# A change to a kernel

A Trainium2 kernel in raw Bass. Each change is traced through the code before it is run; then its result is given, and at the end why.

## The inputs

From the reference program:

~~~python
D_MODEL = 1024
BATCH = 1
SEQ = 512
DEPTH = 1
DEC_BATCH = 8
DEC_SEQ = 1
PAST_LEN = 4096
PAGE_SIZE = 128
MLSTM_HEADS = 4
MLSTM_WIDTH = D_MODEL
MLSTM_HEAD_DIM = MLSTM_WIDTH // MLSTM_HEADS
CHUNK = 128
S5_WIDTH = D_MODEL // 2
S5_GROUP = 16
S5_GROUPS = S5_WIDTH // S5_GROUP
S5_STATE = 64
D_FF = -(-(8 * D_MODEL) // (3 * 256)) * 256
P_TOTAL = 4 * MLSTM_WIDTH + 2 * MLSTM_HEADS + S5_WIDTH + 2 * D_MODEL
EPS = 1e-6
kernel_name = "mlstm_s5_gated_hybrid_step"
~~~

The reference program's inputs, by name, type and shape:

~~~text
x_prompt: float32 [1, 512, 1024]
x_sample: float32 [8, 1, 1024]
state_mlstm_C: float32 [1, 8, 4, 256, 256]
state_mlstm_n: float32 [1, 8, 4, 256]
state_mlstm_m: float32 [1, 8, 4]
state_s5_re: float32 [1, 8, 32, 64]
state_s5_im: float32 [1, 8, 32, 64]
norm_mix_g: float32 [1, 1024]
w_in: float32 [1, 1024, 6664]
b_in: float32 [1, 6664]
mlstm_norm_g: float32 [1, 1024]
w_a: float32 [1, 1024, 1024]
s5_A_re: float32 [1, 32, 64]
s5_A_im: float32 [1, 32, 64]
s5_log_dt: float32 [1, 32]
s5_B_re: float32 [1, 32, 64, 16]
s5_B_im: float32 [1, 32, 64, 16]
s5_C_re: float32 [1, 32, 16, 64]
s5_C_im: float32 [1, 32, 16, 64]
s5_D: float32 [1, 512]
w_glu: float32 [1, 512, 512]
b_glu: float32 [1, 512]
w_b: float32 [1, 512, 1024]
w_out: float32 [1, 1024, 1024]
norm_ffn_g: float32 [1, 1024]
w_ff1: float32 [1, 1024, 2816]
w_ff3: float32 [1, 1024, 2816]
w_ff2: float32 [1, 2816, 1024]
norm_final_g: float32 [1024]
~~~

## The kernel

This version passes the check below. Parts that the changes do not touch are left out, as marked.

~~~python
from contextlib import ExitStack
import concourse.bass as bass
from concourse import mybir
F32 = mybir.dt.float32
F32R = mybir.dt.float32r
ALU = mybir.AluOpType
ACT = mybir.ActivationFunctionType
P = 128
D = 1024
KC = D // P
SEQ, NS = 512, 8
T = SEQ + NS
HALVES = ((0, 256), (256, 264))
H, DH = 4, 256
NE = DH // P
SC = SEQ // P
F_TILES = 22
L = 8
NB = SEQ // L
LEVELS = 6
PAIRS = 4
NCOL = 1 + NB + NS
U = 1024
RING = 3
EPS = 1e-6
N_GATES = 0
N_MIX = 1
PER_HEAD = 9
N_GLU = N_MIX + PER_HEAD * H
N_MERGE = N_GLU + 2
PER_MERGE = 4
N_OUT = N_MERGE + PER_MERGE * KC
N_FF = N_OUT + KC
N_DOWN = N_FF + 2 * F_TILES
DOWN_CUT = (0, 8, 15, 22)
N_UNITS = N_DOWN + 3 * KC
# ... lines 37 to 47 left out
for _name, _n in (("b_re", 1024), ("b_im", 1024), ("c_re", 512), ("c_im", 512),
                  ("s0", 256), ("n0", 64), ("ident", 128), ("m0", 8), ("b_gate", 2), ("hp", H * 10)):
# ... lines 50 to 55 stand in the diff
    def plus(self, k):
        return At(self.static + k, self.coef, self.i)
    def val(self, scale=1, add=0):
        v = self.static * scale + add
        return v if self.i is None else self.coef * scale * self.i + v
    def slot(self):
        return self.static % RING
    def visits(self):
        return At(self.static // RING, self.coef // RING, self.i)
def steps(eng, count, per_step, body, first_unit, loops=None, peel=0):
    loops = (count - peel) // body if loops is None else loops
    for s in range(peel):
        yield At(s), At(first_unit + per_step * s)
    with eng.Fori(0, loops) as i:
        for s in range(peel, peel + body):
            yield At(s, body, i), At(first_unit + per_step * s, per_step * body, i)
    for s in range(peel + loops * body, count):
        yield At(s), At(first_unit + per_step * s)
class Order:
    def __init__(self, eng, sem):
        self.eng, self.sem, self.n, self.base, self.coef, self.i = eng, sem, 0, 0, 0, None
# ... lines 77 to 81 left out
    def add(self, ins):
        ins.then_inc(self.sem, 1)
        self.n += 1
    def settle(self):
        self.eng.wait_ge(self.sem, self.n if self.i is None else self.coef * self.i + self.n)
    def do(self, ins):
        self.add(ins)
        self.settle()
# ... lines 90 to 96 stand in the diff
            return ctx.enter_context(nc.semaphore(name))
        cursor = [-(-nc.sbuf_base // 64) * 64]
        def sb(name, shape, dt=F32, at=None, pad=0):
            n = 4
            for d in shape[1:]:
                n *= d
            if at is not None:
                assert at + n <= nc.sbuf_usable_end
                return nc.alloc_sbuf_tensor_at(name, shape, dt, offset=at)
            t = nc.alloc_sbuf_tensor_at(name, shape, dt, offset=cursor[0])
            cursor[0] += -(-(n + pad) // 64) * 64
            return t
        raw = [sb(f"raw{s}", [P, U]) for s in range(RING)]
# ... lines 110 to 112 left out
        eps = sb("eps", [P, 1])
        half_pi = sb("half_pi", [P, 1])
        gb = sb("gains_biases", [P, 44])
        g_mix, g_ffn, g_fin, b_merge, b_glu = gb[:, 0:8], gb[:, 8:16], gb[:, 16:24], gb[:, 24:40], gb[:, 40:44]
        cur_b = sb("cur_b", [P, 2])
        junk_a = sb("unused_a", [P, 1])
        junk_p = sb("unused_p", [P, 64])
        junk_d = sb("unused_d", [P, 24])
        HH = sb("h_high", [P, KC, T], F32R)
        HL = sb("h_low", [P, KC, T], F32R)
        YS = sb("s5_out", [P, 4, T])
# ... lines 124 to 131 left out
        at_ba = cursor[0]
        BA = sb("b_abar", [P, 2, L, P])
# ... lines 134 to 139 stand in the diff
        vS = sb("v_samples", [P, DH], pad=1536)
        s5p = sb("s5_prompt_out", [P, 2, 16])
        at_wt = cursor[0]
# ... lines 143 to 146 left out
        at_kt = cursor[0]
# ... lines 148 to 152 left out
        HO = sb("head_h", [P, NE, T])
# ... lines 154 to 160 left out
        at_cs = cursor[0]
        CS = sb("c_samples", [P, NS, NE, DH])
        at_vb = cursor[0]
# ... lines 164 to 178 left out
        s0 = smv("s0").rearrange("p (c g b) -> p c g b", c=2, b=NS)
        n0 = smv("n0").rearrange("p (h d b) -> p h d b", h=H, d=NE)
# ... lines 181 to 189 left out
        tb = [sb(f"bbar_tmp{k}", [P, 512], at=at_ba + 2048 * k) for k in range(4)]
        tb2 = [sb(f"bbar_tmp_b{k}", [P, 512], at=at_vb + 2048 * k) for k in range(4)]
# ... lines 192 to 202 stand in the diff
        assert at_small + 2 * 4 * KC * T <= at_ba
        at_late = cursor[0] = at_kt + 4 * 4 * T
        assert at_small + 4 * KC * T <= at_ba
        HAL = sb("heads_low", [P, KC, T], F32R)
# ... lines 207 to 215 stand in the diff
        at_tmp = -(-at_tmp // 64) * 64
        ff_a = [sb(f"ff_a{k}", [P, T], at=at_tmp + 2112 * k) for k in range(2)]
# ... lines 218 to 222 left out
        xacc = sb("x_sq_sum", [P, T], at=at_kt - 2112 * 3)
        assert at_tmp + 2112 * 9 <= at_wt
# ... lines 225 to 230 stand in the diff
        w_hi, w_lo = sem("w_hi"), sem("w_lo")
        unit_done = sem("unit_done")
# ... lines 233 to 240 left out
        u_ready, k0_ready, k1_ready, q0_ready, q1_ready = (sem(n) for n in ("u_ready", "k0_ready", "k1_ready", "q0_ready", "q1_ready"))
# ... lines 242 to 245 left out
        x_used = sem("x_used")
        scanned = sem("scanned")
# ... lines 248 to 251 left out
        num_done, den_abs, h_ready, qn_ready = sem("num_done"), sem("den_abs"), sem("h_ready"), sem("qn_ready")
        kt_done, ks_ready, c_done, co_ready = sem("kt_done"), sem("ks_ready"), sem("c_done"), sem("co_ready")
        y_done, y_raw, ys_ready = sem("y_done"), sem("y_raw"), sem("ys_ready")
        c_in, vs_out, vb_spread, c_scaled, c_new = sem("c_in"), sem("vs_out"), sem("vb_spread"), sem("c_scaled"), sem("c_new")
        smp_done, r_ready, t_done, hs_ready, s5s_ready = sem("smp_done"), sem("r_ready"), sem("t_done"), sem("hs_ready"), sem("s5s_ready")
        hq_ready, rms_done = sem("hq_ready"), sem("rms_done")
        rms_root, ha_ready = sem("rms_root"), sem("ha_ready")
        cs_out, co_out, ha_out = sem("cs_out"), sem("co_out"), sem("ha_out")
        stores_done = sem("stores_done")
# ... lines 261 to 268 stand in the diff
        x2_ready, xsq2, x2_added, fin_root, y_ready, y_out = (sem(n) for n in ("x2_ready", "xsq2", "x2_added", "fin_root", "y_ready", "y_out"))
        block = ctx.enter_context(nc.Block())
        def bcast(ap, axis, shape):
            return ap.unsqueeze(axis).broadcast_to(shape)
        @block.sync
# ... lines 274 to 284 stand in the diff
        @block.scalar
        def _(act):
            def copy(out, in_, **kw):
                return act.activation(out, in_, ACT.Copy, **kw)
            def high(n):
                act.wait_ge(w_in[n.slot()], n.visits().val(16, 16))
                copy(WH[n.slot()][:], raw[n.slot()][:]).then_inc(w_hi, 1)
            def after(n):
                act.wait_ge(unit_done, n.val(1, 1))
                high(n.plus(RING))
# ... lines 295 to 300 left out
            for k in range(KC):
# ... lines 302 to 305 left out
                if k == 1:
# ... lines 307 to 309 left out
                    act.activation(tp[5][:], tp[3][:], ACT.Sin, bias=half_pi[:, 0:1], scale=-1.0).then_inc(s5_trig, 1)
# ... lines 311 to 315 left out
            act.activation(rx[:, 0:256], G[:, B, 0:256], ACT.Sqrt, bias=eps[:, 0:1], scale=1.0 / D).then_inc(rx_root, 1)
            act.activation(rx[:, 256:T], G[:, B + 1, 0:264], ACT.Sqrt, bias=eps[:, 0:1], scale=1.0 / D).then_inc(rx_root, 1)
            for k in range(KC):
                act.wait_ge(xg_ready, k + 1)
                copy(HH[:, k, :], xg[k % 2][:]).then_inc(hh_ready, 1)
# ... lines 321 to 324 left out
            act.activation(gt[4][:], gt[3][:], ACT.Ln, bias=1.0).then_inc(fln, 1)
# ... lines 326 to 330 left out
            act.activation(r24[:], r24[:], ACT.Exp).then_inc(r24_ready, 1)
            after(At(N_MIX + 3))
# ... lines 333 to 345 stand in the diff
                act.wait_ge(y_raw, h + 1)
                act.activation(YS[:, h, :], YS[:, h, :], ACT.Gelu_apprx_tanh).then_inc(ys_ready, 1)
            def body(h):
                n = At(N_MIX + PER_HEAD * h)
# ... lines 350 to 361 left out
                else:
                    act.wait_ge(ha_ready, h)
                    act.wait_ge(mb_in, 16 * h)
                act.activation(emt[:], MB[:, 1, :], ACT.Exp, scale=-1.0)
                for j in range(SC):
                    last = act.activation(Wt[:, j, P * j:SEQ], MB[:, 0, P * j:SEQ], ACT.Exp,
                                          bias=par_of(h, "acol")[:, j:j + 1], scale=-1.0)
# ... lines 369 to 385 left out
                if h >= 1:
                    act.wait_ge(scanned, h)
# ... lines 388 to 394 left out
                act.wait_ge(unit_done, n.val(1, 9))
                act.activation(oS[:, 1, 0:256], G[:, A, 0:256], ACT.Sigmoid, bias=par_of(h, "bias")[:, 6:7])
                act.activation(oS[:, 1, 256:T], G[:, A + 1, 0:264], ACT.Sigmoid, bias=par_of(h, "bias")[:, 6:7]).then_inc(o1_ready, 1)
# ... lines 398 to 407 left out
                last.then_inc(x_used, 1)
                act.wait_ge(c_done, h + 1)
                if h >= 1:
                    act.wait_ge(co_out, 16 * h)
                for d in range(NE):
                    last = copy(CO[:, d, :], G[:, A + d, 0:DH + 1])
# ... lines 414 to 428 stand in the diff
                if h < H - 1:
# ... lines 430 to 466 stand in the diff
                act.wait_ge(fsq_added, m.val(1, 1))
                act.activation(fsq[0][:], X1[:, bass.ds(m.val(), 1), :].squeeze(1), ACT.Square).then_inc(fsq_ready, 1)
                act.wait_ge(xs_ready, m.val(1, 1))
                copy(HH[:, bass.ds(m.val(), 1), :], xs[0][:].unsqueeze(1)).then_inc(xfh_ready, 1)
            act.wait_ge(fsq_summed, 1)
            act.activation(fr[:, 0:256], Q[:, 2, 0:256], ACT.Sqrt, bias=eps[:, 0:1], scale=1.0 / D)
            act.activation(fr[:, 256:T], Q[:, 3, 0:264], ACT.Sqrt, bias=eps[:, 0:1], scale=1.0 / D).then_inc(fr_root, 1)
            for f, n in steps(act, F_TILES, 2, 3, N_FF):
# ... lines 475 to 479 left out
                copy(HIDH[:, bass.ds(f.val(), 1), :], ff_b[0][:].unsqueeze(1)).then_inc(hidh_ready, 1)
            for m, n in steps(act, KC, 3, 2, N_DOWN, loops=3):
# ... lines 482 to 486 left out
                act.activation(fsq[0][:], X1[:, bass.ds(m.val(), 1), :].squeeze(1), ACT.Square).then_inc(xsq2, 1)
            act.wait_ge(fsq_summed, 2)
            act.activation(fr[:, 0:256], Q[:, 2, 0:256], ACT.Sqrt, bias=eps[:, 0:1], scale=1.0 / D)
            act.activation(fr[:, 256:T], Q[:, 3, 0:264], ACT.Sqrt, bias=eps[:, 0:1], scale=1.0 / D).then_inc(fin_root, 1)
# ... lines 491 to 495 left out
        def _(pool):
# ... lines 497 to 500 left out
            def add(o, a, b):
                own.do(tt(o, a, b, ALU.add))
# ... lines 503 to 569 left out
            def build_ca(i):
                csrc = [CR.rearrange("p (t n) -> p t n", t=4), CN[:].rearrange("p (t n) -> p t n", t=4)]
                for c in range(2):
                    own.do(pool.tensor_copy(CA[:, c, 0:1, :], csrc[c][:, bass.ds(i, 1), :]))
                for lev, a, o, w in ((0, 0, 1, 1), (1, 0, 2, 2), (2, 0, 4, 4), (2, 4, 8, 1)):
                    def c3(ap):
                        return ap.rearrange("p k (g c) -> p k g c", c=32)
                    a_re, a_im = (a_tile[:, c, lev, 64:64 + PAIRS].unsqueeze(1).unsqueeze(3).broadcast_to([P, w, PAIRS, 32]) for c in range(2))
                    b_re, b_in = c3(CA[:, 0, a:a + w, :]), c3(CA[:, 1, a:a + w, :])
                    o_re, o_in = c3(CA[:, 0, o:o + w, :]), c3(CA[:, 1, o:o + w, :])
                    f0 = p0[:, 0:w * P].rearrange("p (k g c) -> p k g c", k=w, c=32)
                    f1 = p1[:, 0:w * P].rearrange("p (k g c) -> p k g c", k=w, c=32)
                    mul(f0, b_re, a_re)
                    mul(f1, b_in, a_im)
                    add(o_re, f0, f1)
                    mul(f0, b_in, a_re)
                    mul(f1, b_re, a_im)
                    sub(o_in, f0, f1)
# ... lines 588 to 612 left out
            def guard(s, value):
                g = guards[0] = guards[0] + 1
                pool.wait_ge(s, value)
                return tt(junk_p[:, g:g + 1], junk_p[:, 0:1], junk_p[:, 0:1], ALU.mult)
# ... lines 617 to 620 left out
            def body(h):
# ... lines 622 to 630 left out
                if h == 0:
                    load_cs(0)
                    pool.wait_ge(bbar_ready, 1)
                    spread_half(0)
# ... lines 635 to 641 stand in the diff
                    load_vb(h + 1)
                    pool.wait_ge(baq_act, h + 1)
# ... lines 644 to 652 left out
                pool.dma_start(cp_o[h:h + 1].rearrange("a p n -> (a p) n"), CO[:].rearrange("p a b -> p (a b)")).then_inc(co_out, 16)
                guard(c_new, h + 1)
                guard(smp_done, h + 1)
                pool.dma_start(cs_o[h:h + 1].rearrange("a p n -> (a p) n"), CS[:].rearrange("p a b c -> p (a b c)")).then_inc(cs_out, 16)
# ... lines 657 to 684 stand in the diff
            own = Order(dve, dve_own)
            tt, ts, stt = dve.tensor_tensor, dve.tensor_scalar, dve.scalar_tensor_tensor
            def low(n):
                dve.wait_ge(w_hi, n.val(1, 1))
                tt(WL[n.slot()][:], raw[n.slot()][:], WH[n.slot()][:].bitcast(F32), ALU.subtract).then_inc(w_lo, 1)
            def done(n):
                dve.wait_ge(unit_done, n.val(1, 1))
            credits = [0]
            def credit(s, k=1):
                credits[0] += 1
                dve.memset(junk_d[:, credits[0] - 1:credits[0]], 0.0).then_inc(s, k)
            own.add(dve.memset(ones[:], 1.0))
            dve.memset(half_pi[:], 1.5707963267948966)
            dve.memset(eps[:], EPS).then_inc(consts, 1)
# ... lines 699 to 762 left out
            for c0_, w in HALVES:
                bank = A + (c0_ > 0)
# ... lines 765 to 781 left out
            def k_or_q(h, j):
                n = At(N_MIX + PER_HEAD * h)
                dst, e, pair, ready = ((kT, 0, A, k0_ready), (kT, 1, B, k1_ready), (qT, 0, A, q0_ready), (qT, 1, B, q1_ready))[j]
                done(n.plus(1 + j))
                bias = par_of(h, "bias")[:, 1 + j:2 + j]
                for half, (c, w) in enumerate(HALVES):
                    args = (bias, DH ** -0.5, ALU.add, ALU.mult) if dst is kT else (bias, None, ALU.add)
                    last = ts(dst[:, e, c:c + w], G[:, pair + half, 0:w], *args)
                    if half == 0:
                        own.add(last)
                last.then_inc(ready, 1)
                low(n.plus(1 + j + RING))
# ... lines 794 to 848 left out
            def body(h):
# ... lines 850 to 852 left out
                def take_y(g):
                    dve.wait_ge(y_done, g + 1)
                    stt(YS[:, g, 0:SEQ], YS[:, g, 0:SEQ], par_of(g, "skip"), Q[:, 3, :], ALU.mult, ALU.add).then_inc(y_raw, 1)
# ... lines 856 to 901 left out
                dve.wait_ge(x_used, h + 1)
                g4 = slice(PAIRS * h, PAIRS * h + PAIRS)
# ... lines 904 to 912 left out
                dve.tensor_copy(s_i, S[:, :, :, 1 + NB:NCOL]).then_inc(s5s_ready, 1)
                def doubling(lev):
                    sh = 1 << lev
                    m = NB - sh
                    re = par_of(h, "scan_re")[:, PAIRS * lev:PAIRS * lev + PAIRS].unsqueeze(1).unsqueeze(3).broadcast_to([P, 2, PAIRS, m])
                    im = par_of(h, "scan_im")[:, 2 * PAIRS * lev:2 * PAIRS * (lev + 1)].rearrange("p (c j) -> p c j", c=2).unsqueeze(3).broadcast_to([P, 2, PAIRS, m])
                    src, dst = S[:, :, :, 1:1 + m], S[:, :, :, 1 + sh:1 + NB]
                    a, b = S1[:, :, :, 0:m], S2[:, :, :, 0:m]
                    own.add(tt(a, src, re, ALU.mult))
                    own.do(tt(b, S[:, ::-1, :, 1:1 + m], im, ALU.mult))
# ... lines 923 to 934 stand in the diff
                own.settle()
                own.do(stt(rc[:, 0, :], de[:, 0, :], -1.0, de[:, 0, :], ALU.mult, ALU.max))
                own.do(tt(rc[:, 0, :], rc[:, 0, :], samp[:, 16:24], ALU.max))
# ... lines 938 to 955 stand in the diff
                    own.add(stt(HO[:, e, :], HO[:, e, :], par_of(h, "norm_g")[:, e:e + 1], rs, ALU.mult, ALU.mult))
                own.settle()
                dve.wait_ge(o1_ready, h + 1)
                tt(HO[:], HO[:], oS[:], ALU.mult).then_inc(ha_ready, 1)
# ... lines 960 to 1017 stand in the diff
            dve.wait_ge(x1_in, 16)
# ... lines 1019 to 1025 stand in the diff
                dve.wait_ge(xfl_ready, m.val(1, 1))
# ... lines 1027 to 1033 stand in the diff
                dve.wait_ge(fsq_added, m.val(1, 1))
                tt(facc[:], facc[:], fsq[0][:], ALU.add).then_inc(fsq_added, 1)
                dve.wait_ge(xfh_ready, m.val(1, 1))
                tt(HL[:, mm, :], xs[0][:].unsqueeze(1), HH[:, mm, :].bitcast(F32), ALU.subtract).then_inc(xfl_ready, 1)
# ... lines 1038 to 1043 left out
            for f, n in steps(dve, F_TILES, 2, 3, N_FF):
# ... lines 1045 to 1047 left out
                tt(ff_a[0][:, 256:T], G[:, A + 1, 0:264], fr[:, 256:T], ALU.mult).then_inc(ffa_ready, 1)
                low(n.plus(RING))
                done(n.plus(1))
                tt(ff_b[0][:, 0:256], G[:, B, 0:256], fr[:, 0:256], ALU.mult).then_inc(ffb_half, 1)
                tt(ff_b[0][:, 256:T], G[:, B + 1, 0:264], fr[:, 256:T], ALU.mult).then_inc(ffb_ready, 1)
                low(n.plus(1 + RING))
                dve.wait_ge(ffa_silu, f.val(1, 1))
                dve.wait_ge(ffb_half, f.val(1, 1))
# ... lines 1056 to 1059 left out
                tt(HIDL[:, ff, :], ff_b[0][:].unsqueeze(1), HIDH[:, ff, :].bitcast(F32), ALU.subtract).then_inc(hidl_ready, 1)
            dve.memset(facc[:], 0.0).then_inc(x2_added, 1)
            credit(x2_ready, 2)
            for m, n in steps(dve, KC, 3, 2, N_DOWN, loops=3):
# ... lines 1064 to 1068 left out
                mm = bass.ds(m.val(), 1)
                pair = A if m.static % 2 == 0 else B
# ... lines 1071 to 1081 left out
        def _(pe):
            mm = pe.matmul
# ... lines 1084 to 1097 left out
            def unit(n, hi, lo, pair, cols=range(KC), **kw):
                pe.wait_ge(w_lo, n.val(1, 1))
                last = product(n.slot(), hi, lo, tiles(pair), cols, **kw)
                last.then_inc(unit_done, 1)
            pe.wait_ge(sq_added, KC)
            mm(G[:, B, 0:256], ones[:], xacc[:, 0:256], start=True, stop=True)
            mm(G[:, B + 1, 0:264], ones[:], xacc[:, 256:T], start=True, stop=True).then_inc(sq_summed, 1)
# ... lines 1105 to 1108 left out
            pe.wait_ge(u_ready, 1)
# ... lines 1110 to 1116 left out
            for h in range(H):
                last = mm(Q[:, 1, 24 * h:24 * h + 24], sel[:, h, :], r24[:], start=True, stop=True)
            last.then_inc(cols_done, 1)
# ... lines 1120 to 1132 stand in the diff
                    glu_sig if m % 2 == 0 else unit_done, 1)
            def v_tile(n, tile):
                cols = slice(P * tile, P * tile + P) if tile < 4 else slice(T - P, T)
                out = G[:, A + tile // 2, 256 * (tile % 2):256 * (tile % 2) + 256] if tile < 4 else G[:, B, 0:256]
# ... lines 1137 to 1142 left out
            def y_conv(h):
                pe.wait_ge(scanned, h + 1)
                for d in range(L):
                    mm(Q[:, 3, NB * d:SEQ], Kb[:, d, :], YS[:, h, 0:NB * (L - d)], start=d == 0, stop=False, skip_group_check=True)
                for t in range(L):
                    for c in range(2):
                        for jj in range(PAIRS):
                            last = mm(Q[32 * jj:32 * jj + 32, 3, NB * t:NB * t + NB], CA[:, c, t + 1, 32 * jj:32 * jj + 32],
                                      S[:, c, jj, 0:NB], start=False, stop=t == L - 1 and c == 1, skip_group_check=True)
                last.then_inc(y_done, 1)
            def body(h):
                n = At(N_MIX + PER_HEAD * h)
                pe.wait_ge(w_lo, n.val(1, 7))
# ... lines 1156 to 1203 left out
                for jj in range(PAIRS):
                    for c in range(2):
                        bank, at = B + jj // 2, 144 * (jj % 2) + 72 * c
# ... lines 1207 to 1210 left out
                for d in range(NE):
                    for j in range(SC):
# ... lines 1213 to 1221 stand in the diff
                    for j in range(4):
                        for d in range(NE):
                            last = mm(Q[32 * j:32 * j + 32, 2, 256 * g:256 * g + 256], qT[:, d, T - 32:T], CS[:, 4 * g + j, d, :],
# ... lines 1225 to 1232 stand in the diff
                for g in range(2):
                    for e in range(NE):
                        mm(Q[:, 0, 8 * e + 4 * g:8 * e + 4 * g + 4], emt[:, 256 * g + P * e:256 * g + P * e + P],
                           ident[:, 24 + 4 * g:24 + 4 * g + 100:33], start=True, stop=True)
                for e in range(NE):
                    mm(Q[:, 0, 16:24], ones[:], spl[:, 2, NS * e:NS * e + NS], start=e == 0, stop=e == NE - 1)
                for jj in range(PAIRS):
                    for c in range(2):
                        last = mm(Q[32 * jj:32 * jj + 32, 0, 24:32], CA[:, c, 0, 32 * jj:32 * jj + 32], S[:, c, jj, 1 + NB:NCOL],
# ... lines 1242 to 1252 stand in the diff
                for e in range(NE):
                    last = mm(Q[:, 2, 0:NS], ones[:], HQ[:, e, SEQ:T], start=e == 0, stop=e == NE - 1)
                last.then_inc(rms_done, 1)
# ... lines 1256 to 1286 stand in the diff
                    unit(n, HH, HL, A, ready=xfl_ready, past=1)
                    pe.wait_ge(fsq_added, KC + 1)
                    mm(Q[:, 2, 0:256], ones[:], facc[:, 0:256], start=True, stop=True)
                    mm(Q[:, 3, 0:264], ones[:], facc[:, 256:T], start=True, stop=True).then_inc(fsq_summed, 1)
# ... lines 1291 to 1306 left out
            mm(Q[:, 3, 0:264], ones[:], facc[:, 256:T], start=True, stop=True).then_inc(fsq_summed, 1)
def kernel(**inputs):
# ... lines 1309 to 1315 left out
    w_in, b_in = a["w_in"][0], a["b_in"][0]
# ... lines 1317 to 1321 left out
    wst = np.zeros((N_UNITS, P, U), f32)
# ... lines 1323 to 1328 left out
        wst[n] = chunks(w_in, tile(OFF_U, h)).reshape(P, U)
# ... lines 1330 to 1338 left out
    for m in range(KC):
        n = N_MERGE + PER_MERGE * m
        wst[n] = chunks(w_in, tile(OFF_GB, m)).reshape(P, U)
# ... lines 1342 to 1346 left out
        for j in range(3):
            part = down[:, DOWN_CUT[j]:DOWN_CUT[j + 1]]
# ... lines 1349 to 1376 left out
    for part in ("re", "im"):
# ... lines 1378 to 1380 left out
    s0 = np.stack([a["state_s5_re"][0], a["state_s5_im"][0]])
# ... lines 1382 to 1414 left out
    sp = r["s5p"].reshape(2, 64, 2, 16).transpose(2, 3, 0, 1).reshape(2, 1, 1, 32, 64)
# ... lines 1416 to 1422 left out
~~~

## The check

Each version is built for the chip and then run in the instruction-level simulator with its race detector on. The run must end, and the outputs must be finite and agree with the reference within bounds. A version can fail by a data race, a semaphore race, a deadlock, NaN or inf, wrong values, a read of memory that it has not written, or a refusal by the build. The simulator fills memory that was never written with NaN and refuses most reads of bytes that still belong to an earlier tile.

## Change 1, to the kernel above

~~~diff
--- before.py
+++ after.py
@@ -50,6 +50,18 @@
     SM[_name] = (_at, _at + _n)
     _at += _n
 NSM = _at
+FIRST_FILL = N_GLU
+FILL = tuple(N_MERGE + PER_MERGE * m + part for m, part in ((0, 0), (0, 2), (1, 0), (1, 2), (2, 0))) + (N_GLU, N_GLU + 1) + tuple(
+    N_MERGE + PER_MERGE * m + part for m, part in ((2, 2), (0, 1), (0, 3), (1, 1), (1, 3), (2, 1), (2, 3)))
+AFTER_FILL = FIRST_FILL + len(FILL)
+AT_GLU = FIRST_FILL + 5
+def gate_at(g, m):
+    if m >= 3:
+        return AFTER_FILL + PER_MERGE * (m - 3) + 2 * g
+    return FIRST_FILL + 7 if (g, m) == (1, 2) else FIRST_FILL + 2 * m + g
+def mix_at(g, m):
+    return AFTER_FILL + PER_MERGE * (m - 3) + 2 * g + 1 if m >= 3 else FIRST_FILL + 8 + 2 * m + g
+assert AFTER_FILL % RING == 0
 class At:
     def __init__(self, static, coef=0, i=None):
         self.static, self.coef, self.i = static, coef, i
@@ -90,7 +102,7 @@
 def build(nc, wst, xt, small, apar, vbias, c0, y_o, cp_o, mp_o, s5p_o, cs_o, ns_o, ms_o, s5s_o):
     v_scr = nc.dram_tensor("v_scratch", (NS, DH), F32, kind="Internal").ap()
     mb_scr = nc.dram_tensor("max_scratch", (H, 2, SEQ), F32, kind="Internal").ap()
-    ha_scr = nc.dram_tensor("heads_scratch", (P, KC, T), F32, kind="Internal").ap()
+    ha_scr = nc.dram_tensor("heads_scratch", (P, KC - NE, T), F32, kind="Internal").ap()
     ctx = ExitStack()
     with ctx:
         def sem(name):
@@ -134,6 +146,7 @@
         CA = sb("c_abar", [P, 2, L + 1, P])
         assert cursor[0] - at_ba >= 2 * 4 * 4 * T
         S = sb("s5_state", [P, 2, PAIRS, NCOL])
+        at_s1 = cursor[0]
         S1 = sb("s5_tmp1", [P, 2, PAIRS, NB])
         S2 = sb("s5_tmp2", [P, 2, PAIRS, NB])
         pt = [sb(f"pool_tmp{k}", [P, 4 * P]) for k in range(2)]
@@ -192,11 +205,12 @@
         sel = sb("sel_rows", [H, H, P], at=at_wt + 10560)
         r24 = sb("sample_gates", [H, 24], at=at_wt + 10560 + 2048)
         av = sb("a_row", [H, SEQ], at=at_wt + 10560 + 2048 + 128)
-        HAf = sb("heads_out", [P, KC, T], at=at_wt)
+        HAf = sb("heads_out", [P, KC - NE, T], at=at_kt + 4 * 4 * T + 4 * KC * T)
         X1 = sb("x_residual", [P, KC, T], at=at_wt)
-        YH = sb("s5_high", [P, 4, T], F32R, at=at_ba)
-        YL = sb("s5_low", [P, 4, T], F32R, at=at_ba + 4 * 4 * T)
-        sg = sb("glu_out", [P, 4, T], at=at_kt)
+        sg = sb("glu_out", [P, 4, T], at=at_wt)
+        YH = sb("s5_high", [P, 4, T], F32R, at=at_wt + 4 * 4 * T)
+        YL = sb("s5_low", [P, 4, T], F32R, at=at_vb)
+        SG = sb("first_gates", [P, 4, T], at=at_kt)
         HAH = sb("heads_high", [P, KC, T], F32R, at=at_small)
         Y2H = sb("y2_high", [P, 4, T], F32R, at=at_small + 4 * KC * T)
         Y2L = sb("y2_low", [P, 4, T], F32R, at=at_small + 4 * KC * T + 4 * 4 * T)
@@ -207,9 +221,9 @@
         ML = sb("mix_low", [P, KC, T], F32R)
         assert cursor[0] <= nc.sbuf_usable_end, ("late", cursor[0])
         MH = sb("mix_high", [P, KC, T], F32R, at=at_ba)
-        t1 = sb("merge_a", [P, T], at=at_kt)
-        t2 = sb("merge_b", [P, T], at=at_kt + 2112)
-        t3 = sb("merge_sum", [P, T], at=at_kt + 2 * 2112)
+        t1 = sb("merge_b", [P, T], at=at_s1)
+        t2 = sb("merge_a", [P, T], at=at_s1 + 2112)
+        t3 = sb("merge_sum", [P, T], at=at_s1 + 2 * 2112)
         HIDH = sb("hidden_high", [P, F_TILES, T], F32R, at=at_small)
         HIDL = sb("hidden_low", [P, F_TILES, T], F32R, at=at_kt)
         at_tmp = at_small + 4 * F_TILES * T
@@ -225,6 +239,12 @@
         G = ctx.enter_context(nc.psum_tensor("G", [P, 4, 512], F32))
         Q = ctx.enter_context(nc.psum_tensor("Q", [P, 4, 512], F32))
         A, B = 0, 2
+        def gate_tile(g, m):
+            return SG[:, 2 * m + g, :] if m < 2 else (t1, t2)[g][:]
+        def gate_pair(g, m):
+            return B if g == 0 or m >= 3 else A
+        def mix_pair(g, m):
+            return A if g == 1 or m >= 3 else B
         x_in = [sem(f"x_in{k}") for k in range(4)]
         gb_in, par_in, sm_in = sem("gb_in"), sem("par_in"), sem("sm_in")
         w_in = [sem(f"w_in{s}") for s in range(RING)]
@@ -261,8 +281,8 @@
         small_out, ha_in, x1_in = sem("small_out"), sem("ha_in"), sem("x1_in")
         hah_ready, hal_ready = sem("hah_ready"), sem("hal_ready")
         yh_ready, yl_ready, glu_sig, y2h_ready, y2_raw, y2_ready = (sem(n) for n in ("yh_ready", "yl_ready", "glu_sig", "y2h_ready", "y2_raw", "y2_ready"))
-        gate1_ready, pair1_used, pair2_used, gate2_ready, mix_raw, mh_ready, ml_ready, curb = (sem(n) for n in ("gate1_ready", "pair1_used", "pair2_used", "gate2_ready", "mix_raw", "mh_ready", "ml_ready", "curb"))
-        x1_half, mrg, ffb_half = sem("x1_half"), sem("mrg"), sem("ffb_half")
+        gate_ready, mix_used, mix_raw, mh_ready, ml_ready, curb = (sem(n) for n in ("gate_ready", "mix_used", "mix_raw", "mh_ready", "ml_ready", "curb"))
+        x1_half, ffb_half = sem("x1_half"), sem("ffb_half")
         x1_ready, fsq_ready, fsq_added, fsq_summed, xs_ready, xfh_ready, xfl_ready = (sem(n) for n in ("x1_ready", "fsq_ready", "fsq_added", "fsq_summed", "xs_ready", "xfh_ready", "xfl_ready"))
         fr_root, fr_ready = sem("fr_root"), sem("fr_ready")
         ffa_ready, ffa_silu, ffb_ready, hid_raw, hidh_ready, hidl_ready = (sem(n) for n in ("ffa_ready", "ffa_silu", "ffb_ready", "hid_raw", "hidh_ready", "hidl_ready"))
@@ -274,11 +294,19 @@
         def _(sp):
             for k in range(4):
                 sp.dma_start(X[:, 2 * k:2 * k + 2, :], xt[:, 2 * k:2 * k + 2, :]).then_inc(x_in[k], 16)
-            def load(n):
-                sp.dma_start(raw[n.slot()][:], wst[bass.ds(n.val(), 1)].rearrange("a p n -> (a p) n")).then_inc(w_in[n.slot()], 16)
+            def load(n, unit=None):
+                unit = n.val() if unit is None else unit
+                sp.dma_start(raw[n.slot()][:], wst[bass.ds(unit, 1)].rearrange("a p n -> (a p) n")).then_inc(w_in[n.slot()], 16)
             for n in range(RING):
                 load(At(n))
-            with sp.Fori(1, N_UNITS // RING) as i:
+            with sp.Fori(1, FIRST_FILL // RING) as i:
+                for s in range(RING):
+                    sp.wait_ge(w_lo, RING * i + s - RING + 1)
+                    load(At(s, RING, i))
+            for n in range(FIRST_FILL // RING * RING, AFTER_FILL):
+                sp.wait_ge(w_lo, n - RING + 1)
+                load(At(n), FILL[n - FIRST_FILL] if n >= FIRST_FILL else n)
+            with sp.Fori(AFTER_FILL // RING, N_UNITS // RING) as i:
                 for s in range(RING):
                     sp.wait_ge(w_lo, RING * i + s - RING + 1)
                     load(At(s, RING, i))
@@ -333,13 +361,20 @@
             act.wait_ge(mb_out, 16)
             act.dma_start(MB[:].rearrange("p c t -> p (c t)"), mb_scr[0].rearrange("c t -> (c t)").partition_broadcast(P)).then_inc(mb_first, 16)
             after(At(N_MIX + 4))
+            def gate(g, m):
+                act.wait_ge(unit_done, gate_at(g, m) + 1)
+                if m >= 3:
+                    act.wait_ge(mix_raw, m)
+                t, pair, bias = gate_tile(g, m), gate_pair(g, m), b_merge[:, 2 * m + g:2 * m + g + 1]
+                act.activation(t[:, 0:256], G[:, pair, 0:256], ACT.Sigmoid, bias=bias)
+                act.activation(t[:, 256:T], G[:, pair + 1, 0:264], ACT.Sigmoid, bias=bias).then_inc(gate_ready, 1)
+                high(At(gate_at(g, m) + RING))
             def glu(m):
                 if m % 2 == 1:
-                    after(At(N_GLU + m // 2))
+                    after(At(AT_GLU + m // 2))
                 else:
                     act.wait_ge(glu_sig, m // 2 + 1)
                 pair = A if m % 2 == 0 else B
-                act.wait_ge(smp_done, H)
                 act.activation(sg[:, m, 0:256], G[:, pair, 0:256], ACT.Sigmoid, bias=b_glu[:, m:m + 1])
                 act.activation(sg[:, m, 256:T], G[:, pair + 1, 0:264], ACT.Sigmoid, bias=b_glu[:, m:m + 1]).then_inc(y2_raw, 1)
             def gelu(h):
@@ -414,15 +449,26 @@
                 last.then_inc(co_ready, 1)
                 if h < H - 1:
                     after(n.plus(9))
+                    after(n.plus(10))
+                else:
+                    act.wait_ge(qn_ready, H)
+                    gate(0, 0)
+                    gate(1, 0)
                 act.wait_ge(smp_done, h + 1)
                 copy(emt[:], Q[:, 2, :]).then_inc(r_ready, 1)
                 if h < H - 1:
-                    after(n.plus(10))
+                    after(n.plus(11))
+                else:
+                    gate(0, 1)
                 act.wait_ge(hs_ready, h + 1)
                 act.activation(HQ, HO[:], ACT.Square).then_inc(hq_ready, 1)
                 if h < H - 1:
-                    after(n.plus(11))
                     after(n.plus(12))
+                else:
+                    gelu(h)
+                    for m in range(4):
+                        act.wait_ge(ys_ready, m + 1)
+                        copy(YH[:, m, :], YS[:, m, :]).then_inc(yh_ready, 1)
                 act.wait_ge(rms_done, h + 1)
                 act.activation(rs[:, 0:SEQ], Q[:, 0, :], ACT.Sqrt, bias=eps[:, 0:1], scale=1.0 / DH)
                 act.activation(rs[:, SEQ:T], Q[:, 2, 0:NS], ACT.Sqrt, bias=eps[:, 0:1], scale=1.0 / DH).then_inc(rms_root, 1)
@@ -430,37 +476,33 @@
                     after(n.plus(13))
             for h in range(H):
                 body(h)
-            gelu(H - 1)
-            act.wait_ge(ys_ready, H)
-            act.wait_ge(y_done, H)
+            gate(1, 1)
+            act.wait_ge(small_out, 80)
+            act.wait_ge(ha_in, 16)
+            for k in range(KC - NE):
+                copy(HAH[:, k, :], HAf[:, k, :]).then_inc(hah_ready, 1)
+            act.wait_ge(scanned, H)
+            gate(0, 2)
+            act.wait_ge(ha_ready, H)
+            for e in range(NE):
+                copy(HAH[:, KC - NE + e, :], HO[:, e, :]).then_inc(hah_ready, 1)
             for m in range(4):
-                copy(YH[:, m, :], YS[:, m, :]).then_inc(yh_ready, 1)
-            glu(0)
-            glu(1)
-            glu(2)
-            glu(3)
-            copy(junk_a[:], eps[:]).then_inc(gate2_ready, 1)
+                glu(m)
             for m in range(4):
                 act.wait_ge(y2_ready, m + 1)
                 copy(Y2H[:, m, 0:SEQ].rearrange("p (b t) -> p b t", t=L),
                      sg[:, m, 0:SEQ].rearrange("p (t b) -> p b t", t=L))
                 copy(Y2H[:, m, SEQ:T], sg[:, m, SEQ:T]).then_inc(y2h_ready, 1)
-            for m, n in steps(act, KC, PER_MERGE, 3, N_MERGE, peel=1):
-                act.wait_ge(curb, m.val(1, 1))
-                for g, (t, ready) in enumerate(((t1, gate1_ready), (t2, gate2_ready))):
-                    act.wait_ge(unit_done, n.val(1, 2 * g + 1))
-                    act.wait_ge(ml_ready, m.val(1, 1))
-                    act.activation(t[:, 0:256], G[:, A, 0:256], ACT.Sigmoid, bias=cur_b[:, g:g + 1])
-                    act.activation(t[:, 256:T], G[:, A + 1, 0:264], ACT.Sigmoid, bias=cur_b[:, g:g + 1]).then_inc(ready, 1)
-                    high(n.plus(2 * g + RING))
-                    after(n.plus(2 * g + 1))
-                    if m.i is None and m.static == 0 and g == 0:
-                        act.wait_ge(small_out, 80)
-                        act.wait_ge(ha_in, 16)
-                        for k in range(KC):
-                            copy(HAH[:, k, :], HAf[:, k, :]).then_inc(hah_ready, 1)
-                act.wait_ge(mix_raw, m.val(1, 1))
-                copy(MH[:, bass.ds(m.val(), 1), :], t3[:].unsqueeze(1)).then_inc(mh_ready, 1)
+            gate(1, 2)
+            for m in range(KC):
+                if m >= 3:
+                    gate(0, m)
+                after(At(mix_at(0, m)))
+                if m >= 3:
+                    gate(1, m)
+                after(At(mix_at(1, m)))
+                act.wait_ge(mix_raw, m + 1)
+                copy(MH[:, m, :], t3[:]).then_inc(mh_ready, 1)
             for m, n in steps(act, KC, 1, 3, N_OUT):
                 after(n)
                 act.wait_ge(x1_ready, m.val(1, 4))
@@ -635,7 +677,7 @@
                     spread_uq(0)
                 else:
                     pool.wait_ge(y_done, h)
-                build_ca(h)
+                    build_ca(h)
                 build_bp(h)
                 if h < H - 1:
                     guard(v_ready, h + 1)
@@ -657,28 +699,31 @@
                 if h < H - 1:
                     guard(cs_out, 16 * h + 16)
                     load_cs(h + 1)
-                guard(ha_ready, h + 1)
-                pool.dma_start(ha_scr[:, 2 * h:2 * h + 2, :], HO[:]).then_inc(ha_out, 16)
+                    guard(ha_ready, h + 1)
+                    pool.dma_start(ha_scr[:, 2 * h:2 * h + 2, :], HO[:]).then_inc(ha_out, 16)
             p0, p1 = pt[0][:], pt[1][:]
             load_vb(0)
             take_powers(0)
             build_ba(0)
             pool.wait_ge(built_ba, 1)
+            build_ca(0)
             pool.wait_ge(gates_ready, 1)
             for h in range(H):
                 body(h)
-            guard(ha_out, 16 * H)
-            pool.dma_start(HAf[:], ha_scr).then_inc(ha_in, 16)
+            guard(qn_ready, H)
+            pool.dma_start(ns_o, n0).then_inc(small_out, 16)
             pool.dma_start(mp_o, m_out[:, 0:1]).then_inc(small_out, 16)
             pool.dma_start(ms_o, m_out[:, 1:1 + NS]).then_inc(small_out, 16)
-            pool.wait_ge(scanned, H)
+            guard(s5s_ready, H)
+            pool.dma_start(s5s_o, s0).then_inc(small_out, 16)
+            guard(scanned, H)
             pool.dma_start(s5p_o, s5p[:]).then_inc(small_out, 16)
-            pool.dma_start(s5s_o, s0).then_inc(small_out, 16)
-            pool.dma_start(ns_o, n0).then_inc(small_out, 16)
-            guard(co_out, 16 * H)
-            guard(cs_out, 16 * H).then_inc(stores_done, 1)
+            guard(ha_out, 16 * (H - 1))
+            guard(cs_out, 16 * H)
+            pool.dma_start(HAf[:], ha_scr).then_inc(ha_in, 16)
+            guard(co_out, 16 * H).then_inc(stores_done, 1)
             pool.wait_ge(small_out, 80)
-            pool.wait_ge(hal_ready, KC)
+            pool.wait_ge(yl_ready, 8)
             pool.dma_start(X1[:], xt).then_inc(x1_in, 16)
         @block.vector
         def _(dve):
@@ -923,12 +968,27 @@
                     own.do(tt(a, a, b, ALU.add))
                     own.do(tt(dst, dst, a, ALU.add))
                 more = h < H - 1
+                def filled(unit):
+                    done(At(unit))
+                    low(At(unit + RING))
+                def end_scan():
+                    doubling(5)
+                    dve.tensor_copy(s5p[:, :, g4], S[:, :, :, NB]).then_inc(scanned, 1)
                 doubling(0)
                 if more:
                     take_u(h + 1)
                 doubling(1)
                 if more:
                     k_or_q(h + 1, 0)
+                else:
+                    filled(gate_at(0, 0))
+                doubling(2)
+                if more:
+                    k_or_q(h + 1, 1)
+                else:
+                    doubling(3)
+                    filled(gate_at(1, 0))
+                    doubling(4)
                 dve.wait_ge(t_done, h + 1)
                 own.add(dve.tensor_copy(de[:, 0, :], Q[:, 0, 16:24]))
                 own.add(stt(YS[:, h, SEQ:T], YS[:, h, SEQ:T], par_of(h, "skip"), Q[:, 0, 24:32], ALU.mult, ALU.add))
@@ -938,18 +998,14 @@
                 own.do(dve.reciprocal(rc[:, 0, :], rc[:, 0, :]))
                 tt(HO[:, :, SEQ:T], Q[:, 0, 0:16].rearrange("p (e b) -> p e b", e=NE), bcast(rc[:, 0, :], 1, [P, NE, NS]),
                    ALU.mult).then_inc(hs_ready, 1)
-                doubling(2)
                 if more:
-                    k_or_q(h + 1, 1)
-                doubling(3)
-                if more:
+                    doubling(3)
                     k_or_q(h + 1, 2)
-                doubling(4)
-                def end_scan():
-                    doubling(5)
-                    dve.tensor_copy(s5p[:, :, g4], S[:, :, :, NB]).then_inc(scanned, 1)
-                if not more:
+                    doubling(4)
+                else:
                     end_scan()
+                    filled(gate_at(0, 1))
+                    take_y(h)
                 dve.wait_ge(rms_root, h + 1)
                 own.do(dve.reciprocal(rs, rs))
                 for e in range(NE):
@@ -960,58 +1016,55 @@
                 if more:
                     k_or_q(h + 1, 3)
                     end_scan()
-                else:
-                    take_y(h)
             dve.wait_ge(s5_params, 1)
             for h in range(H):
                 body(h)
-            dve.wait_ge(yh_ready, 4)
             for m in range(4):
+                dve.wait_ge(yh_ready, m + 1)
                 tt(YL[:, m, :], YS[:, m, :], YH[:, m, :].bitcast(F32), ALU.subtract).then_inc(yl_ready, 1)
-            done(At(N_GLU))
-            low(At(N_GLU + RING))
+            done(At(gate_at(1, 1)))
+            low(At(gate_at(1, 1) + RING))
+            dve.wait_ge(hah_ready, KC)
+            for e in range(NE):
+                tt(HAL[:, KC - NE + e, :], HO[:, e, :], HAH[:, KC - NE + e, :].bitcast(F32), ALU.subtract).then_inc(hal_ready, 1)
+            done(At(gate_at(0, 2)))
+            low(At(gate_at(0, 2) + RING))
+            dve.wait_ge(hal_ready, NE)
+            dve.wait_ge(stores_done, 1)
+            for k in range(KC - NE):
+                tt(HAL[:, k, :], HAf[:, k, :], HAH[:, k, :].bitcast(F32), ALU.subtract).then_inc(hal_ready, 1)
             for m in range(4):
-                if m == 3:
-                    done(At(N_GLU + 1))
-                    low(At(N_GLU + 1 + RING))
                 dve.wait_ge(y2_raw, m + 1)
                 tt(sg[:, m, :], sg[:, m, :], YS[:, m, :], ALU.mult).then_inc(y2_ready, 1)
+                if m % 2 == 1:
+                    done(At(AT_GLU + m // 2))
+                    low(At(AT_GLU + m // 2 + RING))
             for m in range(4):
                 dve.wait_ge(y2h_ready, m + 1)
                 own.add(tt(Y2L[:, m, 0:SEQ].rearrange("p (b t) -> p b t", t=L),
                            sg[:, m, 0:SEQ].rearrange("p (t b) -> p b t", t=L),
                            Y2H[:, m, 0:SEQ].rearrange("p (b t) -> p b t", t=L).bitcast(F32), ALU.subtract))
                 tt(Y2L[:, m, SEQ:T], sg[:, m, SEQ:T], Y2H[:, m, SEQ:T].bitcast(F32), ALU.subtract).then_inc(yl_ready, 1)
-            credit(pair2_used)
-            credit(ml_ready)
-            for m, n in steps(dve, KC, PER_MERGE, 3, N_MERGE, peel=1):
-                dve.tensor_copy(cur_b[:], b_merge[:, bass.ds(m.val(2), 2)]).then_inc(curb, 1)
-                done(n)
-                low(n.plus(RING))
-                done(n.plus(1))
-                for g, (t, sig, used) in enumerate(((t1, gate1_ready, pair1_used), (t2, gate2_ready, pair2_used))):
-                    if g == 1:
-                        done(n.plus(2))
-                        low(n.plus(2 + RING))
-                        done(n.plus(3))
-                    dve.wait_ge(sig, m.val(1, 1 + g))
-                    own_wait = used
-                    tt(t[:, 0:256], t[:, 0:256], G[:, B, 0:256], ALU.mult).then_inc(mrg, 1)
-                    tt(t[:, 256:T], t[:, 256:T], G[:, B + 1, 0:264], ALU.mult).then_inc(used, 1)
-                    low(n.plus(2 * g + 1 + RING))
-                    if m.i is None and m.static == 0 and g == 0:
-                        dve.wait_ge(stores_done, 1)
-                        for k in range(KC):
-                            dve.wait_ge(hah_ready, k + 1)
-                            tt(HAL[:, k, :], HAf[:, k, :], HAH[:, k, :].bitcast(F32), ALU.subtract).then_inc(hal_ready, 1)
-                dve.wait_ge(mrg, m.val(2, 2))
-                dve.wait_ge(pair1_used, m.val(1, 1))
-                dve.wait_ge(pair2_used, m.val(1, 2))
-                dve.wait_ge(ml_ready, m.val(1, 1))
-                tt(t3[:], t1[:], t2[:], ALU.add).then_inc(mix_raw, 1)
-                dve.wait_ge(mh_ready, m.val(1, 1))
-                mm = bass.ds(m.val(), 1)
-                tt(ML[:, mm, :], t3[:].unsqueeze(1), MH[:, mm, :].bitcast(F32), ALU.subtract).then_inc(ml_ready, 1)
+            done(At(gate_at(1, 2)))
+            low(At(gate_at(1, 2) + RING))
+            for m in range(KC):
+                for g in range(2):
+                    t, pair = gate_tile(g, m), mix_pair(g, m)
+                    if m >= 3:
+                        done(At(gate_at(g, m)))
+                        low(At(gate_at(g, m) + RING))
+                    done(At(mix_at(g, m)))
+                    dve.wait_ge(gate_ready, 2 * m + g + 1)
+                    own.add(tt(t[:, 0:256], t[:, 0:256], G[:, pair, 0:256], ALU.mult))
+                    tt(t[:, 256:T], t[:, 256:T], G[:, pair + 1, 0:264], ALU.mult).then_inc(mix_used, 1)
+                    low(At(mix_at(g, m) + RING))
+                own.settle()
+                dve.wait_ge(mix_used, 2 * m + 2)
+                if m >= 1:
+                    dve.wait_ge(ml_ready, m)
+                tt(t3[:], gate_tile(0, m), gate_tile(1, m), ALU.add).then_inc(mix_raw, 1)
+                dve.wait_ge(mh_ready, m + 1)
+                tt(ML[:, m, :], t3[:], MH[:, m, :].bitcast(F32), ALU.subtract).then_inc(ml_ready, 1)
             dve.memset(facc[:], 0.0).then_inc(fsq_added, 1)
             credit(x1_ready, 3)
             credit(xfl_ready)
@@ -1019,7 +1072,7 @@
             for m, n in steps(dve, KC, 1, 3, N_OUT):
                 done(n)
                 mm = bass.ds(m.val(), 1)
-                bank = 2 * (m.static % 3)
+                bank = 2 * ((m.static + 1) % 3)
                 src = [(G if bank < 4 else Q)[:, (bank + h) % 4:(bank + h) % 4 + 1, 0:w] for h, (_, w) in enumerate(HALVES)]
                 tt(X1[:, mm, 0:256], X1[:, mm, 0:256], src[0], ALU.add).then_inc(x1_half, 1)
                 tt(X1[:, mm, 256:T], X1[:, mm, 256:T], src[1], ALU.add).then_inc(x1_ready, 1)
@@ -1027,7 +1080,7 @@
                 dve.tensor_copy(cur_b[:, 0:1], g_ffn[:, mm]).then_inc(curb, 1)
                 dve.wait_ge(x1_half, m.val(1, 1))
                 dve.wait_ge(x1_ready, m.val(1, 4))
-                dve.wait_ge(curb, m.val(1, KC + 1))
+                dve.wait_ge(curb, m.val(1, 1))
                 ts(xs[0][:], X1[:, mm, :].squeeze(1), cur_b[:, 0:1], None, ALU.mult).then_inc(xs_ready, 1)
                 low(n.plus(RING))
                 dve.wait_ge(fsq_ready, m.val(1, 1))
@@ -1120,13 +1173,11 @@
             pe.wait_ge(k1_ready, 1)
             unit(At(N_MIX + 4), HH, HL, B)
             def glu(m):
-                n = At(N_GLU + m // 2)
+                n = At(AT_GLU + m // 2)
                 pe.wait_ge(w_lo, n.val(1, 1))
                 pe.wait_ge(yl_ready, 4)
-                if m == 0:
-                    pe.wait_ge(co_ready, H)
-                elif m == 1:
-                    pe.wait_ge(x_used, H)
+                if m < 2:
+                    pe.wait_ge(gate_ready, 4 + m)
                 else:
                     pe.wait_ge(y2_raw, m - 1)
                 product(n.slot(), YH, YL, tiles(A if m % 2 == 0 else B), range(4), w0=4 * (m % 2)).then_inc(
@@ -1213,9 +1264,10 @@
                         last = mm(G[:, A + d, 0:DH + 1], KS[:, j, P * d:P * d + P], V[:, j, :], start=j == 0, stop=j == SC - 1)
                 last.then_inc(c_done, 1)
                 more = h < H - 1
-                if more:
-                    pe.wait_ge(x_used, h + 1)
-                    unit(n.plus(9), HH, HL, B)
+                pe.wait_ge(x_used, h + 1)
+                unit(n.plus(9), HH, HL, B)
+                pe.wait_ge(co_ready, h + 1)
+                unit(n.plus(10), HH, HL, A)
                 pe.wait_ge(c_new, h + 1)
                 pe.wait_ge(h_ready, h + 1)
                 for g in range(2):
@@ -1225,8 +1277,10 @@
                                       start=d == 0, stop=d == NE - 1)
                 last.then_inc(smp_done, 1)
                 if more:
-                    pe.wait_ge(co_ready, h + 1)
-                    unit(n.plus(10), HH, HL, A)
+                    pe.wait_ge(u_ready, h + 2)
+                else:
+                    pe.wait_ge(gate_ready, 1)
+                unit(n.plus(11), HH, HL, B)
                 pe.wait_ge(r_ready, h + 1)
                 pe.wait_ge(qn_ready, h + 1)
                 pe.wait_ge(s5s_ready, h + 1)
@@ -1242,11 +1296,10 @@
                                   start=c == 0, stop=c == 1)
                 last.then_inc(t_done, 1)
                 if more:
-                    pe.wait_ge(u_ready, h + 2)
-                    unit(n.plus(11), HH, HL, B)
-                if more:
                     pe.wait_ge(k0_ready, h + 2)
                     unit(n.plus(12), HH, HL, A)
+                else:
+                    y_conv(h)
                 pe.wait_ge(hq_ready, h + 1)
                 for e in range(NE):
                     mm(Q[:, 0, :], ones[:], HQ[:, e, 0:SEQ], start=e == 0, stop=e == NE - 1)
@@ -1256,31 +1309,49 @@
                 if more:
                     pe.wait_ge(k1_ready, h + 2)
                     unit(n.plus(13), HH, HL, B)
+                else:
+                    pe.wait_ge(gate_ready, 2)
+                    unit(n.plus(12), HH, HL, A)
+                    pe.wait_ge(gate_ready, 3)
+                    unit(n.plus(13), HH, HL, B)
             for h in range(H):
                 body(h)
-            y_conv(H - 1)
-            glu(0)
-            glu(1)
-            glu(2)
-            glu(3)
-            for m, n in steps(pe, KC, PER_MERGE, 3, N_MERGE):
-                pe.wait_ge(gate2_ready, m.val(1, 1))
-                unit(n, HH, HL, A)
-                pe.wait_ge(pair2_used, m.val(1, 1))
-                pe.wait_ge(yl_ready, 8)
-                unit(n.plus(1), Y2H, Y2L, B, cols=range(4))
-                pe.wait_ge(gate1_ready, m.val(1, 1))
-                unit(n.plus(2), HH, HL, A)
-                pe.wait_ge(pair1_used, m.val(1, 1))
-                pe.wait_ge(hal_ready, KC)
-                unit(n.plus(3), HAH, HAL, B)
-            pe.wait_ge(pair2_used, KC + 1)
+            for m in range(4):
+                glu(m)
+            pe.wait_ge(y2_raw, 3)
+            unit(At(gate_at(1, 2)), HH, HL, gate_pair(1, 2))
+            for m in range(KC):
+                if m >= 3:
+                    if m == 3:
+                        pe.wait_ge(mix_used, 5)
+                    else:
+                        pe.wait_ge(gate_ready, 2 * m)
+                    unit(At(gate_at(0, m)), HH, HL, B)
+                if m == 0:
+                    pe.wait_ge(y2_raw, 4)
+                    pe.wait_ge(yl_ready, 8)
+                else:
+                    pe.wait_ge(mix_used, 2 * m if m >= 3 else 2 * m - 1)
+                unit(At(mix_at(0, m)), Y2H, Y2L, mix_pair(0, m), cols=range(4))
+                if m >= 3:
+                    pe.wait_ge(gate_ready, 2 * m + 1)
+                    unit(At(gate_at(1, m)), HH, HL, B)
+                    pe.wait_ge(mix_used, 2 * m + 1)
+                elif m == 0:
+                    pe.wait_ge(gate_ready, 6)
+                    pe.wait_ge(hal_ready, KC)
+                else:
+                    pe.wait_ge(mix_used, 2 * m)
+                unit(At(mix_at(1, m)), HAH, HAL, A)
+            pe.wait_ge(gate_ready, 2 * KC)
             for m, n in steps(pe, KC, 1, 3, N_OUT, peel=2):
                 if m.i is None and m.static == 0:
-                    unit(n, MH, ML, 0, ready=ml_ready, past=1)
-                else:
+                    unit(n, MH, ML, B, ready=ml_ready)
+                else:
+                    if m.i is None and m.static == 1:
+                        pe.wait_ge(mix_used, 2 * KC)
                     pe.wait_ge(x1_ready, m.val(1, 1))
-                    unit(n, MH, ML, 2 * (m.static % 3))
+                    unit(n, MH, ML, 2 * ((m.static + 1) % 3))
             for f, n in steps(pe, F_TILES, 2, 3, N_FF, peel=1):
                 if f.i is None and f.static == 0:
                     pe.wait_ge(x1_ready, KC + 3)
~~~

### Trace

1. Hunks in order.
- Unit numbering: FILL, AFTER_FILL, AT_GLU, `gate_at`, `mix_at`.
- `ha_scr` and `HAf` shrink to six chunks. HAf, YH, YL, sg and t1 to t3 move; SG is new, at `at_kt`.
- New pair helpers. `gate_ready` and `mix_used` replace the old gate semaphores.
- Sync: the load order is remapped.
- ACT: the first gates and the YH copies are pulled into head 3, the HAH copies now come before the GLUs, and the merge is unrolled.
- Pool: `build_ca(0)` moves earlier; the store tail is reordered.
- DVE: fills are added, `doubling` calls move, HAL is split, and the merge is unrolled.
- PE: units 9 to 13 now run for every head, `y_conv(3)` moves, and the merge and output banks change.

2. Numbers. N_GLU = 37, N_MERGE = 39, N_OUT = 71, N_UNITS = 147. FILL has 5+2+7 = 14 entries, so AFTER_FILL = 51 and 51 % 3 = 0. Gates sit at 37, 38, 39, 40, 41, 44; GLU at 42, 43; mixes at 45 to 50. FILL[7] = N_MERGE+10 is gate (1,2) at 44, and FILL[8] = N_MERGE+1 is mix (0,0) at 45. `gate_at(0,3)` = 51 = N_MERGE+12, so natural order resumes. Sync loads 3..35, then 36..50, then 51..146. No gap.

3. Do the `high` calls stay in unit order? In head 3, n = 28. `gate(0,0)` gives high(40), then 41, 42, 43, 44 from gates (1,0), (0,1), (1,1), (0,2). `glu(1)` gives 45, `glu(3)` 46, and `gate(1,2)` 47. m=0 gives 48 and 49, m=2 gives 52 and 53, and `gate(0,3)` gives 54. DVE `low` runs 40, 41, 42 from `filled`, then 43, 44, 45, 46, 47, 48 and on. Both are monotone, and each follows the matching `done`.

4. Can head 3 deadlock? DVE `filled(37)` needs `w_hi` 41, from ACT `gate(0,0)`, which waits `qn_ready` H. PE waits the same `qn_ready` before `t_done`, and the DVE lines from `doubling(0)` to the `t_done` wait hold no such increment, so it comes earlier. `filled(38)` needs `gate(1,0)` and unit 38 after `co_ready`, which ACT gives first. PE then does smp and unit 39 (gate_ready 1). ACT makes `r_ready`, PE gives `t_done`, and DVE gives `hs_ready` and `scanned`. `filled(39)` needs high(42) from `gate(0,1)`, which does not wait on `hs_ready`. `y_conv(3)` then feeds `take_y`, and `gelu(3)` follows. PE finishes rms, since `hq_ready` precedes gelu on ACT. No cycle.

5. PSUM pairs. Unit 37 takes B after `x_used` 4, 38 takes A after `co_ready` 4, 39 takes B after gate_ready 1, 40 takes A after 2, and 41 takes B after 3. GLU 0 takes A after 4 and GLU 1 takes B after 5; GLU 2 and 3 wait y2_raw 1 and 2. Unit 44 takes A after y2_raw 3. Mix (0,0) takes B after y2_raw 4, and (1,0) takes A after gate_ready 6. Middle trip m=3: gate B after mix_used 5, mix A after 6, gate B after gate_ready 7, mix A after mix_used 7. For m=7, gate (0,7) waits gate_ready 14. Output unit 0 takes B after gate_ready 16, unit 1 takes Q, and unit 2 takes A after mix_used 16. DVE's `2 * ((m.static + 1) % 3)` matches. Every reuse is ordered, as the Trainium skill's PSUM page asks per bank.

6. Earlier k units for h < 3: unit 10 now precedes smp, so `k_or_q(h+1, 0)` may overwrite kT sooner. The printed sample matmul reads qT, not kT. The q halves still follow units 12 and 13, after smp. The producers of `c_new` are left out, so their kT reads are undecided by the print.

7. Does HAH clobber the per-head parameters DVE still reads? SM columns before `hp` sum to 1024+1024+512+512+256+64+128+8+2 = 3530 floats, or 14120 bytes if the table starts at zero. HAH[0..5] ends at 12480. HAH[6] covers `hp`, and ACT writes it only after `ha_ready` H, when `norm_g` has been read. s0 is covered by `small_out` 80.

8. SG is 8320 bytes over kT and qT. The first two slices follow `qn_ready` H; slice 2 follows smp_done. HAL begins at `at_kt` + 8320, adjacent. HAf begins at +24960, exactly after HAL's 16640. Its DMA waits `cs_out` 64. ML may overlap HAf, but ML is written after DVE's HAL reads and `hah_ready` 8.

9. HAL[6..7] is written before `stores_done`; HAL[0..5] after it and after `hal_ready` 2, which protects HO there. Could CO lie under HAL[6..7] or HAf, since `co_out` is awaited last? Its address is left out. It stays open.

10. sg and YH lie in `at_wt`..+16640. YH is written before rs and after `hs_ready`, so emt has been read. Addresses of rs and HQ are left out. X1's DMA waits `yl_ready` 8, which follows y2_raw 4 (all YH reads) and the last sg reads. YL at `at_vb` is written after head 3, and `c_new` precedes smp.

11. t1 at `at_s1` is written by `gate(0,2)` after `scanned` H. t2 reaches 96 bytes into pt0 and t3 into pt1; ACT has waited `ha_in` and DVE `stores_done`, both behind Pool's last use. For m ≥ 3, gates wait `mix_raw` m, so the previous add has read both.

12. Merge arithmetic: the first half is counted on `own` and settled, the second on `mix_used` 2m+2. `ml_ready` m guards t3, and `mh_ready` m+1 guards the ML read. No credit remains on `ml_ready`, and the output unit drops `past=1` to match. `curb` drops its eight merge increments, and its output wait becomes m+1, which the new count meets.

13. `build_ca(0)` now runs before Pool waits `bbar_ready` and `gates_ready`. It reads a_tile (after `take_powers(0)`), CR and CN. The writer of CN is left out. Heads 1 to 3 still rebuild behind `y_done`.

14. Pool tail: five small stores reach 80. `ha_scr` holds 6 chunks written by heads 0 to 2; `ha_out` 48 matches. Chunks 6 and 7 come directly from HO.

15. Forecast: all printed counts, slot orders and bank reuses close. The riskiest visible access is ACT writing HAH while DVE still normalises head 3, closed by `act.wait_ge(ha_ready, H)` before chunks 6 and 7. A data race through hidden placements (CO, CN) is the remaining doubt. The version is expected to pass.

Verdict before the run: it passes the check (chance of passing: 70 in 100).

### Result

The version passed the check. It also gave the right result on a Trainium2 chip.

## Why change 1 passed

A near version read memory that it had not written, or went out of bounds:

~~~text
RuntimeError: Attempt to read data for sbuf tensor heads_out_139 (id: 96) accessed memory that's potentially conflicting with
  - heads_low_148 (line 118, 
~~~

From that version to this one:

~~~diff
--- before.py
+++ after.py
@@ -206,5 +206,5 @@
         r24 = sb("sample_gates", [H, 24], at=at_wt + 10560 + 2048)
         av = sb("a_row", [H, SEQ], at=at_wt + 10560 + 2048 + 128)
-        HAf = sb("heads_out", [P, KC - NE, T], at=at_cs)
+        HAf = sb("heads_out", [P, KC - NE, T], at=at_kt + 4 * 4 * T + 4 * KC * T)
         X1 = sb("x_residual", [P, KC, T], at=at_wt)
         sg = sb("glu_out", [P, 4, T], at=at_wt)
~~~

The easiest place to break is the overlay of `HAf` on the late buffers. With T = 520, `at_late` is `at_kt` + 8320 and `HAL` takes 16640 bytes, up to `at_kt` + 24960. `HAf` starts exactly there and takes 12480 bytes, so it misses `HAL`.

This matters because DVE now writes `HAL[:, KC - NE + e, :]` first and only later reads `HAf[:, k, :]` for six more chunks. Any `HAf` byte under `HAL` could be lost before that read.

The near version had `at=at_cs`, and its run refused a read of `heads_out` because the bytes conflict with `heads_low`. The offset of `at_cs` is not printed. The message shows that the buffers met; which write took the bytes is not named, the likely one being a `HAL` chunk. The single differing line cures this.

`ML` comes next from the cursor, so `HAf` lies on its first six chunks. That is sound: DVE waits `hah_ready` KC, which covers ACT's copies of `HAf`, and issues its own `HAf` reads, whose `hal_ready` PE awaits at KC before unit `mix_at(1, 0)`. `ML` is first written after that unit is done.

The deciding rule is the checker's, from the message and the check's text: most reads of bytes now owned by another tile are refused.

The trace in hindsight. Step 8 decided it: it put `HAL` at +8320 and `HAf` at +24960, "exactly after HAL's 16640", and it ordered `ML` after the reads. It said only that `ML` may overlap `HAf`; by the printed allocation order it does, from the first byte. The final step named `HAH` as the riskiest access, not this placement. The pass settles for this program the doubts about `CO` under `HAL` or `HAf`, the `CN` writer, and the early kT overwrite. Steps 6, 9, 10 and 13 rested on left-out lines, as did the table start in step 7, the kT and qT placement in step 8, and the `qn_ready` producer in step 4.

To carry over. When a change moves a staging buffer into an overlay and also reorders which chunks of the destination are written first, add up both byte ranges and check that no destination chunk lies on a source chunk still to be read.
